# A change to a kernel

A Trainium2 kernel in Tile. Each change is traced through the code before it is run; then its result is given, and at the end why.

## The inputs

From the reference program:

~~~python
D_MODEL = 1024
BATCH = 1
SEQ = 512
DEPTH = 1
N_MEM = 256
BLOCK = 128
FOX_HEADS = 8
FOX_HD = 64
SWA_HEADS = 8
SWA_KV_HEADS = 2
SWA_HD = 64
WINDOW = 128
MEM_HEADS = 4
MEM_HD = 128
N_BRANCH = 3
PEER_HEADS = 8
N_KEYS = 128
N_EXPERTS = N_KEYS * N_KEYS
PEER_QD = 256
PEER_TOPK = 16
PEER_CHUNK = 128
EPS = 1e-6
NEG_INF = -1e30
FOX_W = FOX_HEADS * FOX_HD
SWA_W = SWA_HEADS * SWA_HD
SWA_KV_W = SWA_KV_HEADS * SWA_HD
MEM_W = MEM_HEADS * MEM_HD
IN_WIDTHS = (FOX_W, FOX_W, FOX_W, FOX_HEADS, SWA_W, SWA_KV_W, SWA_KV_W, MEM_W, N_BRANCH * D_MODEL)
IN_COLS = 3 * FOX_W + FOX_HEADS + SWA_W + 2 * SWA_KV_W + MEM_W + N_BRANCH * D_MODEL
kernel_name = 'hybrid_fox_swa_mem_peer_block'
_drawn_inputs = setup_inputs
def setup_inputs(seed: int = 0) -> dict:
    key = jax.random.key(seed)
    ks = jax.random.split(key, 25)
    L = DEPTH
    D = D_MODEL
    def nrm(k, shape, scale):
        return scale * jax.random.normal(k, shape, jnp.float32)
    return {
        'x': nrm(ks[0], (BATCH, SEQ, D), 1.0),
        'mem': nrm(ks[1], (BATCH, N_MEM, D), 1.0),
        'norm1_g': 1.0 + nrm(ks[2], (L, D), 0.02),
        'w_in': nrm(ks[3], (L, D, IN_COLS), D ** -0.5),
        'b_gate': nrm(ks[4], (L, N_BRANCH * D), 0.02),
        'b_forget': 2.0 + nrm(ks[5], (L, FOX_HEADS), 0.5),
        'fox_q_g': 1.0 + nrm(ks[6], (L, FOX_HD), 0.02),
        'fox_k_g': 1.0 + nrm(ks[7], (L, FOX_HD), 0.02),
        'swa_q_g': 1.0 + nrm(ks[8], (L, SWA_HD), 0.02),
        'swa_k_g': 1.0 + nrm(ks[9], (L, SWA_HD), 0.02),
        'swa_sinks': nrm(ks[10], (L, SWA_HEADS), 0.5),
        'mem_norm_g': 1.0 + nrm(ks[11], (L, D), 0.02),
        'w_mem_kv': nrm(ks[12], (L, D, 2 * MEM_W), D ** -0.5),
        'mem_q_g': 1.0 + nrm(ks[13], (L, MEM_HD), 0.02),
        'mem_k_g': 1.0 + nrm(ks[14], (L, MEM_HD), 0.02),
        'w_fox_o': nrm(ks[15], (L, FOX_W, D), FOX_W ** -0.5),
        'w_swa_o': nrm(ks[16], (L, SWA_W, D), SWA_W ** -0.5),
        'w_mem_o': nrm(ks[17], (L, MEM_W, D), MEM_W ** -0.5),
        'w_out': nrm(ks[18], (L, D, D), D ** -0.5),
        'norm2_g': 1.0 + nrm(ks[19], (L, D), 0.02),
        'w_peer_q': nrm(ks[20], (L, D, PEER_HEADS * PEER_QD), D ** -0.5),
        'peer_keys1': nrm(ks[21], (L, PEER_HEADS, N_KEYS, PEER_QD // 2), (PEER_QD // 2) ** -0.5),
        'peer_keys2': nrm(ks[22], (L, PEER_HEADS, N_KEYS, PEER_QD // 2), (PEER_QD // 2) ** -0.5),
        'peer_u': nrm(ks[23], (L, N_EXPERTS, D), D ** -0.5),
        'peer_v': nrm(ks[24], (L, N_EXPERTS, D), (PEER_HEADS * PEER_TOPK) ** -0.5),
    }
def setup_inputs(seed=0):
    import zlib
    import numpy as np
    out = dict(_drawn_inputs(seed))
    spreads = {}
    factors = {'norm1_g': 6.286,
     'b_gate': 8.0,
     'fox_q_g': 8.0,
     'fox_k_g': 8.0,
     'swa_q_g': 8.0,
     'swa_k_g': 8.0,
     'swa_sinks': 105.589,
     'mem_norm_g': 8.0,
     'mem_q_g': 8.0,
     'mem_k_g': 8.0,
     'norm2_g': 47.834}
    for name, (base, spread) in spreads.items():
        noise = np.random.default_rng([zlib.crc32(name.encode()), seed]).standard_normal(out[name].shape)
        drawn = base * np.exp(spread * noise) if base else spread * noise
        out[name] = jnp.asarray(drawn.astype(out[name].dtype))
    for name, factor in factors.items():
        out[name] = (out[name] * factor).astype(out[name].dtype)
    return out
~~~

## The kernel

This version passes the check below. Parts that the changes do not touch are left out, as marked.

~~~python
from contextlib import ExitStack
import concourse.bass as bass
import concourse.tile as tile
from concourse import mybir
from concourse._compat import with_exitstack
F32 = mybir.dt.float32
F32R = mybir.dt.float32r
BF16 = mybir.dt.bfloat16
I32 = mybir.dt.int32
U32 = mybir.dt.uint32
AF = mybir.ActivationFunctionType
OP = mybir.AluOpType
AX = mybir.AxisListType
S, D, NB, KC = 512, 1024, 4, 8
NMEM = 256
EPS = 1e-6
TOPK = 16
PH = 8
NK = 128
NJ = PH * TOPK
NC = 64
GROUPS = ((0,), (1, 2, 3))
BIG = 3
DENSE = (2, 3)
ND = len(DENSE)
TD = 128 * ND
FIRST_U, COVER, DURING, AFTER = 8, 24, 25, 0
PRE_U = 13
KEPT = FIRST_U + COVER
SPILT = (128 - KEPT) // 3
AMONG, UNWEIGHED = 1.0, 14
LAG = FIRST_U + COVER + DURING + AFTER
GA_LATE = 6
URING, URING_V = 6, 3
VFAR = 3
PLAIN_ROWS, V_EARLY = 12, 5
GQ_PARTS = 2
RAW_MORE = 5
STEPS_U = 4
SPARE, STEPS_N = 4, 0.95
AHD = 3
GSPLIT = 4
GT = 4
TG = 32
GK = 4
WSLOT = 4 * 264
AHEAD, ROWS_IN, MORE = 4, 5, 2
UNREAD = 36
LATER = 400
PACE = {"search": 20.0, "choose": 8.0, "rows": 3.5}
EARLY_ROWS, PER_ROW = 183, 4.6
@with_exitstack
def tile_block(ctx: ExitStack, tc: tile.TileContext, t: dict, out: bass.AP):
    nc = tc.nc
    V, A, PE, G = nc.vector, nc.scalar, nc.tensor, nc.gpsimd
    consts = ctx.enter_context(tc.tile_pool(name="consts", bufs=1))
    big = ctx.enter_context(tc.tile_pool(name="big", bufs=1))
    small = ctx.enter_context(tc.tile_pool(name="small", bufs=4))
    psum = ctx.enter_context(tc.tile_pool(name="psum", bufs=2, space=bass.MemoryType.PSUM))
    dram = ctx.enter_context(tc.tile_pool(name="dram", bufs=1, space=bass.MemoryType.DRAM))
    wp = ctx.enter_context(tc.tile_pool(name="wp", bufs=3))
    ep = ctx.enter_context(tc.tile_pool(name="ep", bufs=1, side="right"))
    BANKS = {"mm": 2, "tp": 2, "sc": 2, "tg": 1, "acc": 1}
    mixing, two = ExitStack(), []
    mixed = mixing.enter_context(tc.tile_pool(name="mixed", bufs=1, space=bass.MemoryType.PSUM))
    def bank(tag):
        return (mixed if BANKS[tag] == 1 else psum).tile([128, 512], F32, tag=tag, name=tag, bufs=BANKS[tag])
    side, credit, inside, pace = [iter(())], [0.0], [False], ["search"]
    def pump(part=1.0):
        if inside[0]:
            return
        inside[0] = True
        credit[0] += part * PACE[pace[0]]
        while credit[0] > 0:
            if pace[0] == "search":
                cost = next(side[0], None)
            else:
                with tc.high_priority(-LATER):
                    cost = next(side[0], None)
            if cost is None:
                credit[0] = 0.0
                break
            credit[0] -= cost
        inside[0] = False
    due, share = [0.0], [0.0]
    early, loads = [], [2]
    def load_raw(src, n):
        loads[0] += 1
        pool = early[0] if early and loads[0] % (RAW_MORE + 3) >= 3 else wp
        raw = pool.tile([128, WSLOT], F32, tag="raw", name="raw")
        fill(raw, src, n)
        return raw
    def fill(raw, src, n):
        if len(src.shape) == 3:
            nc.sync.dma_start(raw[:, :n].rearrange("p (c w) -> p c w", c=src.shape[0]), src.rearrange("c p w -> p c w"))
        else:
            nc.sync.dma_start(raw[:, :n], src)
    def load(src, n, w, fetch=None, cast=None):
        pump()
        raw = (fetch or load_raw)(src, n * w)
        hi = wp.tile([128, WSLOT], F32R, tag="whi", name="whi")
        (cast or A.copy)(hi[:, :n * w], raw[:, :n * w])
        return raw[:, :n * w], hi[:, :n * w], n, src.shape[0] if len(src.shape) == 3 else 1
    def rest(loaded, pool):
        raw, hi, n, c = loaded
        w = raw.shape[1]
        lo = wp.tile([128, WSLOT], F32R, tag="wlo", name="wlo")[:, :w]
# ... lines 108 to 115 left out
        return [x.rearrange("p (n w) -> p n w", n=n) for x in (hi, lo)]
    def load_split(src, n, w, pool=None, fetch=None, cast=None):
        return rest(load(src, n, w, fetch, cast), share[0] if pool is None else pool)
    def split(hi, lo, src):
        A.copy(hi, src)
        V.tensor_sub(lo, src, hi.bitcast(F32))
    def mm3(ps, l, r, first=True, last=True):
        (lh, ll), (rh, rl) = l, r
        PE.matmul(ps, lh, rh, start=first, stop=False)
        PE.matmul(ps, lh, rl, start=False, stop=False)
        PE.matmul(ps, ll, rh, start=False, stop=last)
    def small_f(n, tag, bufs=None):
        return small.tile([128, n], F32, tag=tag, name=tag, **({"bufs": bufs} if bufs else {}))
    def wide(tag, nb, dt=F32):
        slot = big.tile([128, (1 if tag == "mg0" else BIG) * D], dt, tag=tag, name=tag)
        return slot[:, :nb * D]
    def by_token(x):
        return x.rearrange("p (b d) -> p b d", d=D)
    def by_k(x):
        return x.rearrange("p (k s) -> p k s", k=KC)
    def chunks(x):
        return [x[:, k] for k in range(x.shape[1])]
    def pair(nb):
        return [by_k(wide(tag, nb, F32R)) for tag in ("hhi", "hlo")]
    xg = by_token(wide("mg0", 1))
    cst = consts.tile([128, 5, 128], F32, name="cst")
# ... lines 142 to 145 left out
    pp = pre.enter_context(tc.tile_pool(name="pp", bufs=2))
    distb = pp.tile([128, 256], BF16, name="distb", bufs=1)
    V.memset(distb, 0.0)
    unread = bank("mm")
    for _ in range(UNREAD):
        PE.matmul(unread[:, :256], distb[:, :128], distb, start=True, stop=True)
    ident, tri, caus, iota, ones = (cst[:, i] for i in range(5))
    gcol = consts.tile([128, 46], F32, name="gcol")
    tc.keep_in_program_order(nc.scalar.dma_start(gcol, t["g_cols"]))
    first_w = []
    for half in range(2):
        first_w.append(wp.tile([128, WSLOT], F32, tag="raw", name="raw"))
# ... lines 158 to 160 left out
    eps = consts.tile([128, 24], F32, name="eps")
    V.memset(eps, EPS)
    mhalf = consts.tile([128, 24], F32, name="mhalf")
    V.memset(mhalf, -0.5)
    def rsqrt_mean(ss, n, size):
        v = small.tile([128, 24], F32, tag="rsv", name="rsv")[:, :n]
        y = small.tile([128, 24], F32, tag="rsy", name="rsy")[:, :n]
        V.scalar_tensor_tensor(v, ss, 1.0 / size, eps[:, :n], op0=OP.mult, op1=OP.add)
        G.tensor_tensor(y, v, mhalf[:, :n], op=OP.pow)
        return y
    def squares(x, dst):
        junk = big.tile([128, D], BF16, tag="junk", name="junk")
        A.activation(junk[:, :x.shape[1]], x, AF.Square, accum_out=dst)
    def new_sums(parts):
        return small.tile([128, BIG, 4], F32, tag="sums", name="sums", bufs=2)[:, :, :parts]
    def factors(sums, nb):
        ss = small_f(BIG, "rss", 2)[:, :nb]
        V.reduce_sum(ss, sums[:, :nb], axis=AX.X)
        return rsqrt_mean(ss, nb, D)
    def diagonals(r, nb):
        dg = small.tile([128, BIG, 128], F32, tag="dg", name="dg", bufs=1)
        for b in range(nb):
            A.activation(dg[:, b], ident, AF.Copy, scale=r[:, b:b + 1])
        return dg
    def turn(xs, g, hi, lo, dg=None, tags=("tp", "sc")):
        w = 128 * len(xs)
        for dc in range(KC):
# ... lines 188 to 195 left out
            if lo:
                V.scalar_tensor_tensor(lo[dc], ps[:, :w], g[:, dc:dc + 1], hi[dc].bitcast(F32),
                                       op0=OP.mult, op1=OP.subtract)
    def norm_t(xs, sums, g, hi, lo, tags=("tp", "sc")):
        turn(xs, g, hi, lo, diagonals(factors(sums, len(xs)), len(xs)), tags)
    xsum = new_sums(2)
# ... lines 202 to 204 left out
    hT = [chunks(by_k(x)) for x in (ep.tile([128, D], F32R, tag="own", name="own"),
                                    pp.tile([128, D], F32R, name="ownlo", bufs=1))]
    norm_t([xg[:, 0]], xsum, g1, *hT, tags=("tp", "sc", "tp", "sc", "tg", "acc", "mm", "tp"))
    identb = consts.tile([128, 128], BF16, name="identb")
    V.tensor_copy(identb, ident)
    hb = consts.tile([128, 24], F32, name="hb")
    nc.sync.dma_start(hb, t["b_gate_cols"])
    hbh = consts.tile([128, 24], F32, name="hbh")
# ... lines 213 to 216 left out
    grow = consts.tile([128, 16], F32, name="grow")
    rows = t["g_rows"]
    nc.sync.dma_start(grow, bass.AP(tensor=rows.tensor, offset=rows.offset, ap=[[0, 128], [1, 16]]))
    b_forget, sinks = grow[:, 0:8], grow[:, 8:16]
    causb = consts.tile([128, 128], BF16, name="causb")
    V.tensor_copy(causb, caus)
    nsink = consts.tile([128, 8], F32, name="nsink")
    V.tensor_scalar(nsink, sinks, -1.0, None, op0=OP.mult)
    slope = pp.tile([128, 8, 128], BF16, name="slope", bufs=1)
    def biases():
        raw = pp.tile([128, 256], F32, tag="sq", name="dist")
        nc.sync.dma_start(raw, t["c_dist"])
        V.tensor_copy(distb, raw)
        for h in range(8):
            tc.keep_in_program_order(A.mul(slope[:, h], ident, 2.0 ** -(h + 1)))
    def gemm_nat(lhs, src, n, nb, use, more=None, fetch=None, cast=None):
# ... lines 233 to 249 left out
    def gemm_plain(lhs, src, n, use, fetch):
        ps = bank("mm")[:, :n]
# ... lines 252 to 261 left out
        use(0, ps)
    def halves(two):
        return two[:, :, :512], two[:, :, 512:]
    def gemm_tr(h, src):
        w = load_split(src, 8, 128)
        ps = bank("mm")[:, :h[0][0].shape[1]]
        for dc in range(KC):
            mm3(ps, (w[0][:, dc], w[1][:, dc]), (h[0][dc], h[1][dc]), dc == 0, dc == KC - 1)
        return ps
    def heads(lhs, src, nb, nh, hd, pad=0, n=None, also=None, fetch=None, cast=None):
        z = pp.tile([128, BIG, 4 * 66], F32, tag="qn", name="qn")
        z = z[:, :nb, :nh * (hd + pad)].rearrange("p b (h d) -> p b h d", h=nh)
        ss = small_f(BIG * 4, "hss")[:, :nb * nh]
        def use(b, ps):
            A.copy(z[:, b, :, :hd], ps[:, :nh * hd].rearrange("p (h d) -> p h d", h=nh))
            sq = pp.tile([128, 256], F32, tag="sq", name="sq")[:, :nh * hd]
            A.square(sq, ps[:, :nh * hd])
            V.reduce_sum(ss[:, b * nh:b * nh + nh], sq.rearrange("p (h d) -> p h d", h=nh), axis=AX.X)
            if also:
                also(b, ps)
# ... lines 282 to 294 left out
        per = 512 // w
# ... lines 296 to 304 left out
    def p_t(p, tiles):
        ps = bank("tp")
        for i in range(tiles):
            PE.transpose(ps[:, i * 128:(i + 1) * 128], p[:, i * 128:(i + 1) * 128], ident)
        pT = pp.tile([128, 512], F32, tag="pT", name="pT")
        A.copy(pT[:, :tiles * 128], ps[:, :tiles * 128])
        return pT
    def new_p():
        return pp.tile([128, 512], F32, tag="p", name="p")
    def new_oT(g):
        return tuple(pp.tile([128, 4, BIG * 128], F32R, tag=n, name=n, bufs=1)[:, :, :128 * len(GROUPS[g])]
                     for n in ("ohi", "olo"))
    def finish(oT, po, den, nh, hd, i0, lb):
        w = nh * hd
        V.reciprocal(den, den)
        o = pp.tile([128, 512], F32, tag="o", name="o", bufs=1)
        V.tensor_mul(o[:, :w].rearrange("p (h d) -> p h d", h=nh), po[:, :w].rearrange("p (h d) -> p h d", h=nh),
                     den[:, :, None].to_broadcast([128, nh, hd]))
        ps = bank("tp")
        for i in range(w // 128):
            PE.transpose(ps[:, i * 128:(i + 1) * 128], o[:, i * 128:(i + 1) * 128], ident)
        dst = slice(i0, i0 + w // 128), slice(lb * 128, (lb + 1) * 128)
        split(oT[0][:, dst[0], dst[1]], oT[1][:, dst[0], dst[1]], ps[:, :w].rearrange("p (u t) -> p u t", t=128))
    sv = pp.tile([128, NB, 128], F32, name="sv", bufs=1)
    skT = pp.tile([128, 1, S], F32, name="skT", bufs=1)
    xf = consts.tile([128, NB, 8], F32, name="xf")
    cum = consts.tile([128, NB, 8], F32, name="cum")
    def urgent(g):
        return tc.high_priority(LATER) if g == 0 else ExitStack()
    def skvf(g, hT):
        bl = GROUPS[g]
        nb = len(bl)
        bs = slice(bl[0], bl[0] + nb)
        def also(b, ps):
            A.copy(sv[:, bl[b]], ps[:, 128:256])
            A.copy(xf[:, bl[b]], ps[:, 256:264])
            with urgent(g):
                V.tensor_add(xf[:, bl[b]], xf[:, bl[b]], b_forget)
        first = dict(fetch=lambda src, n: first_w.pop(0), cast=V.tensor_copy) if g == 0 else {}
        skn = heads(hT, t["w_skvf"], nb, 2, 64, n=264, also=also, **first)
        tr_heads(skT[:, :, bl[0] * 128:(bl[0] + nb) * 128], skn, g_sk,
                 [lambda b: skn[:, b].rearrange("p h d -> p (h d)")])
        ab = small.tile([128, BIG, 8], F32, tag="ab", name="ab", bufs=2)[:, :nb]
        with urgent(g):
            A.activation(ab, xf[:, bs], AF.Abs)
            A.activation(ab, ab, AF.Exp, scale=-1.0)
            A.activation(ab, ab, AF.Ln, bias=1.0)
            V.scalar_tensor_tensor(xf[:, bs], xf[:, bs], 0.0, ab, op0=OP.min, op1=OP.subtract)
            ps = bank("tg")
            for i, b in enumerate(bl):
                for j in range(b):
                    PE.matmul(ps[:, i * 8:i * 8 + 8], ones, xf[:, j], start=j == 0, stop=False)
                PE.matmul(ps[:, i * 8:i * 8 + 8], tri, xf[:, b], start=b == 0, stop=True)
            V.tensor_copy(cum[:, bs].rearrange("p b h -> p (b h)"), ps[:, :nb * 8])
    def memory():
# ... lines 360 to 362 left out
        mT = [chunks(big.tile([128, BIG * D], F32R, tag=tag, name="mT")[:, :KC * NMEM].rearrange(
# ... lines 364 to 373 left out
    mkT = pp.tile([128, 4, NMEM], F32, name="mkT", bufs=1)
    mv = pp.tile([128, 2, 512], F32, name="mv", bufs=1)
    fkT, fv = {}, {}
    def new_q(g):
        return pp.tile([128, 4, BIG * 128], F32, tag="qT", name="qT", bufs=1)[:, :, :128 * len(GROUPS[g])]
    def fox_qkv(g, c, hT):
# ... lines 380 to 382 left out
        if g == 0:
            fkT[c] = pp.tile([128, 4, S], F32, tag="kT", name="kT")
# ... lines 385 to 392 left out
        for i in (c,) if g else ((0, 1) if c == 0 else ()):
            if g == 0:
                fv[i] = pp.tile([128, NB, 256], F32, tag="v", name="v")
# ... lines 396 to 398 left out
        qT = new_q(g)
        tr_heads(qT, qn, g_fq, [lambda b, h=h: qn[:, b, h, :] for h in range(4)])
        return qT
    def fox(g, c, qT, oT):
        kT, v = fkT[c], fv[c]
        for lb, qb in enumerate(GROUPS[g]):
            n = (qb + 1) * 128
            po, den = bank("acc"), small_f(4, "fden")
            for h in range(4):
# ... lines 408 to 412 left out
                V.tensor_reduce(nm, sc[:, :n], axis=AX.X, op=OP.max, negate=True)
                A.activation(p[:, :n], sc[:, :n], AF.Exp, bias=nm, accum_out=den[:, h:h + 1])
                pT = p_t(p, qb + 1)
                for k in range(qb + 1):
                    PE.matmul(po[:, h * 64:(h + 1) * 64], pT[:, k * 128:(k + 1) * 128],
                              v[:, k, h * 64:(h + 1) * 64], start=k == 0, stop=k == qb)
            finish(oT, po, den, 4, 64, 2 * c, lb)
    def window_q(g, hT):
        qT = new_q(g)
        qs = [heads(hT, t["w_nat"][6 + c], len(GROUPS[g]), 4, 64) for c in range(2)]
        for c, qn in enumerate(qs):
            tr_heads(qT[:, 2 * c:2 * c + 2], qn, g_sq,
                     [lambda b, i=i: qn[:, b, 2 * i:2 * i + 2, :].rearrange("p h d -> p (h d)") for i in range(2)])
        return qT
    def window(g, qT, oT):
        for lb, qb in enumerate(GROUPS[g]):
            nt = 2 if qb else 1
            lo, n = 256 - nt * 128, nt * 128
            po, den = bank("acc"), small_f(8, "wden")
            for c in range(4):
                pump(0.5)
                sc = [bank("sc") for _ in range(2)]
                for i in range(2):
                    PE.matmul(sc[i][:, :n], slope[:, c + 4 * i], distb[:, lo:], start=True, stop=False)
                for i in range(2):
                    PE.matmul(sc[i][:, :n], qT[i * 64:i * 64 + 64, c, lb * 128:(lb + 1) * 128],
                              skT[i * 64:i * 64 + 64, 0, (qb + 1) * 128 - n:(qb + 1) * 128],
                              start=False, stop=True)
                nm, es, p = small_f(2, "nm"), small_f(2, "es"), new_p()
                for i in range(2):
                    V.tensor_reduce(nm[:, i:i + 1], sc[i][:, :n], axis=AX.X, op=OP.max, negate=True)
                V.tensor_tensor(nm, nm, nsink[:, c:c + 5:4], op=OP.min)
                V.tensor_sub(es, nm, nsink[:, c:c + 5:4])
                A.activation(es, es, AF.Exp)
                for i in range(2):
                    A.activation(p[:, i * n:(i + 1) * n], sc[i][:, :n], AF.Exp, bias=nm[:, i:i + 1],
# ... lines 449 to 451 left out
                for i in range(2):
                    cols = slice(c * 128 + i * 64, c * 128 + i * 64 + 64)
                    for k in range(nt):
                        PE.matmul(po[:, cols], pT[:, (i * nt + k) * 128:(i * nt + k + 1) * 128],
                                  sv[:, qb - nt + 1 + k, i * 64:i * 64 + 64], start=k == 0, stop=k == nt - 1)
            finish(oT, po, den, 8, 64, 0, lb)
    def memory_q(g, hT):
        qT = new_q(g)
        qs = [heads(hT, t["w_nat"][8 + c], len(GROUPS[g]), 2, 128) for c in range(2)]
        for c, qn in enumerate(qs):
            tr_heads(qT[:, 2 * c:2 * c + 2], qn, g_mq, [lambda b, h=h: qn[:, b, h, :] for h in range(2)])
        return qT
    def recall(g, qT, oT):
        for lb in range(len(GROUPS[g])):
            po, den = bank("acc"), small_f(4, "fden")
            for i in range(2):
                pump(0.5)
                sc = bank("sc").rearrange("p (g k) -> p g k", g=2)
                nm, p = small_f(2, "nm"), new_p()
                for j in range(2):
                    PE.matmul(sc[:, j], qT[:, 2 * i + j, lb * 128:(lb + 1) * 128], mkT[:, 2 * i + j, :],
                              start=True, stop=True)
                V.tensor_reduce(nm, sc, axis=AX.X, op=OP.max, negate=True)
                for j in range(2):
                    A.activation(p[:, j * 256:(j + 1) * 256], sc[:, j], AF.Exp, bias=nm[:, j:j + 1],
                                 accum_out=den[:, 2 * i + j:2 * i + j + 1])
                pT = p_t(p, 4)
                for j in range(2):
                    h = 2 * i + j
                    for k in range(2):
                        PE.matmul(po[:, h * 128:(h + 1) * 128], pT[:, (2 * j + k) * 128:(2 * j + k + 1) * 128],
                                  mv[:, k, h * 128:(h + 1) * 128], start=k == 0, stop=k == 1)
            finish(oT, po, den, 4, 128, 0, lb)
    def new_g(w):
        return pp.tile([128, BIG * 128], F32, tag="g", name="g", bufs=KC)[:, :w]
    def gates(g, i, hT, ccs=range(4)):
        gs = []
        for cc in ccs:
            c0 = 8 * i + 2 * cc
            if len(GROUPS[g]) == 1:
                bias = pp.tile([128, 256], F32, tag="sq", name="bias")
                for c in range(2):
                    A.activation(bias[:, c * 128:(c + 1) * 128], ident, AF.Copy, scale=hb[:, c0 + c:c0 + c + 1])
                gs.append(new_g(256))
                gemm_nat(hT, halves(t["w_tr"][c0:c0 + 2]), 256, 1,
                         lambda b, ps: A.activation(gs[-1], ps, AF.Tanh, scale=0.5), more=bias)
                continue
            for c in range(2):
                ps = gemm_tr(hT, t["w_tr"][c0 + c])
                gs.append(new_g(ps.shape[1]))
                A.activation(gs[-1], ps, AF.Tanh, bias=hbh[:, c0 + c:c0 + c + 1], scale=0.5)
        return gs
    def branch(grp, i, merged, oT, gs):
        def gated(dst, g, ps):
            if i == 0:
                V.scalar_tensor_tensor(dst, g, 1.0, ps, op0=OP.add, op1=OP.mult)
            else:
                V.scalar_tensor_tensor(g, g, 1.0, ps, op0=OP.add, op1=OP.mult)
                V.tensor_add(dst, dst, g)
        for cc in range(4):
            wo = load_split(t["w_o"][4 * i + cc], 4, 256)
            if len(GROUPS[grp]) == 1:
                ps = bank("mm")[:, :256]
                for kc in range(4):
                    mm3(ps, (oT[0][:, kc, :], oT[1][:, kc, :]), (wo[0][:, kc], wo[1][:, kc]), kc == 0, kc == 3)
                gated(merged[:, cc * 256:(cc + 1) * 256], gs[cc], ps)
                continue
            for c in range(2):
                ps = bank("mm")[:, :oT[0].shape[2]]
                cols = slice(c * 128, c * 128 + 128)
                for kc in range(4):
                    mm3(ps, (wo[0][:, kc, cols], wo[1][:, kc, cols]), (oT[0][:, kc, :], oT[1][:, kc, :]),
                        kc == 0, kc == 3)
                gated(by_k(merged)[:, 2 * cc + c], gs[2 * cc + c], ps)
    def rows_in_psum():
        mixing.close()
        pool = ctx.enter_context(tc.tile_pool(name="two", bufs=1, space=bass.MemoryType.PSUM))
        two.append(pool.tile([128, D], F32, name="two"))
        assert done[0] >= NJ
        share[0] = 1.0
    def mixers(g, hT):
        nb = len(GROUPS[g])
        skvf(g, hT)
        oT = new_oT(g)
        qT = fox_qkv(g, 0, hT)
        if g == 0:
            memory()
            biases()
        fox(g, 0, qT, oT)
        qT = fox_qkv(g, 1, hT)
        fox(g, 1, qT, oT)
        merged = wide(f"mg{g}", nb)
        gs = gates(g, 0, hT)
        qT = window_q(g, hT)
        branch(g, 0, merged, oT, gs)
        oT = new_oT(g)
        window(g, qT, oT)
        gs = gates(g, 1, hT)
        qT = memory_q(g, hT)
        branch(g, 1, merged, oT, gs)
        oT = new_oT(g)
        recall(g, qT, oT)
        if g:
            rows_in_psum()
        gs = gates(g, 2, hT)
        if g == 0:
            get_x()
        branch(g, 2, merged, oT, gs)
        mT = [by_k(ep.tile([128, D], F32, tag="own", name="own"))] if nb == 1 else pair(nb)
        if nb == 1:
            for q in range(2):
                ps = bank("tp")
                for i in range(4):
                    PE.transpose(ps[:, i * 128:(i + 1) * 128], merged[:, (4 * q + i) * 128:(4 * q + i + 1) * 128], ident)
                ps, dst = ps.rearrange("p (k s) -> p k s", k=4), slice(4 * q, 4 * q + 4)
                A.activation(mT[0][:, dst], ps, AF.Copy, scale=0.5)
        else:
            for ct, src in enumerate(chunks(by_k(merged))):
                A.activation(mT[0][:, ct], src, AF.Copy, scale=0.5)
                V.scalar_tensor_tensor(mT[1][:, ct], src, 0.5, mT[0][:, ct].bitcast(F32),
                                       op0=OP.mult, op1=OP.subtract)
        mT = [chunks(x) for x in mT]
        x1, sums = by_token(wide(f"mg{g}", nb)), new_sums(4)
        for c in range(4):
            xs = [new_g(256) for _ in range(nb)]
            cols = slice(c * 256, c * 256 + 256)
            for lb, b in enumerate(GROUPS[g]):
                nc.sync.dma_start(xs[lb], t["x"][b * 128:(b + 1) * 128, cols])
            def use(b, ps):
                V.tensor_add(x1[:, b, cols], xs[b], ps)
                squares(x1[:, b, cols], sums[:, b, c:c + 1])
            if nb == 1:
                gemm_plain(mT[0], t["w_out"][c], 256, use, load_raw)
            else:
                gemm_nat(mT, t["w_out"][c], 256, nb, use)
        return x1, sums
    x1, gate, acts, eidx, chosen, h2n = {}, {}, {}, {}, {}, {}
    rstd = ep.tile([128, NB], F32, name="rstd")
    for b in (0, 1):
        eidx[b] = ep.tile([128, NJ], I32, name=f"eidx{b}")
        acts[b] = ep.tile([128, NJ], F32, name=f"acts{b}")
    gates_of = [ep.tile([128, len(bl), TOPK, PH], F32, name=f"gate{g}") for g, bl in enumerate(GROUPS)]
    for g, bl in enumerate(GROUPS):
        for i, b in enumerate(bl):
            gate[b] = gates_of[g][:, i].rearrange("p s h -> p (s h)")
            if b in DENSE:
                chosen[b] = [ep.tile([128, NJ], F32, name=f"e{i}_{b}") for i in (1, 2)]
    class Found:
        def __init__(self, pool, nb):
            self.ids = [pool.tile([128, nb, PH, TOPK], U32, name=f"ids{i}") for i in range(2)]
            self.best = pool.tile([128, nb, PH, TOPK], F32, name="best")
            self.pos = pool.tile([128, nb, PH, TOPK], U32, name="pos")
    ROWS = ((0, 1, 16, 0), (1, 3, 8, 16), (4, 4, 4, 40), (8, 8, 1, 56))
    def search(qq, h2T, f, nb, fetch=None):
        def top16(v, i, src, n):
            tmp = qq.tile([128, 128], F32, tag="tmp", name="tmp")
            V.max(v[:, 0:8], src)
            V.max_index(i[:, 0:8], v[:, 0:8], src)
            V.match_replace(tmp[:, :n], v[:, 0:8], src, -3.0e38)
            V.max(v[:, 8:16], tmp[:, :n])
            V.max_index(i[:, 8:16], v[:, 8:16], tmp[:, :n])
        pairs = {}
        def candidates(v12):
            cand = qq.tile([128, nb, NC], F32, tag="cand", name="cand")
            for i0, ni, nj, c0 in ROWS:
                G.tensor_tensor(cand[:, :, c0:c0 + ni * nj].rearrange("p b (i j) -> p b i j", j=nj),
                                v12[:, :, 0, i0:i0 + ni, None].to_broadcast([128, nb, ni, nj]),
                                v12[:, :, 1, None, :nj].to_broadcast([128, nb, ni, nj]), op=OP.add)
            return cand
        def top_pairs(h):
            if h not in pairs:
                return
            cand = pairs.pop(h)
            for b in range(nb):
                top16(f.best[:, b, h], f.pos[:, b, h], cand[:, b], NC)
                yield 1.2
        def scores(h):
            s = []
            keys = qq.tile([128, 2, NK], F32, tag="keys", name="keys")
            nc.sync.dma_start(keys, t["keysT"][:, 2 * h:2 * h + 2])
            qp = qq.tile([128, 2, 128 * nb], F32, tag="qp", name="qp")
# ... lines 633 to 643 left out
            for half in range(2):
# ... lines 645 to 648 left out
                sc = qq.tile([128, nb, NK], F32, tag="s", name="s", bufs=2 * (deep + 1))
# ... lines 650 to 654 left out
        for h in range(PH):
# ... lines 656 to 658 left out
            v12 = qq.tile([128, nb, 2, TOPK], F32, tag="v12", name="v12")
# ... lines 660 to 666 left out
    def weigh(pool, f, g):
        nb = len(GROUPS[g])
        ex = pool.tile([128, nb, PH, TOPK], F32, name="ex")
        V.tensor_sub(ex, f.best, f.best[:, :, :, 0:1].to_broadcast([128, nb, PH, TOPK]))
        for b in range(nb):
            bf = ex[:, b].rearrange("p h s -> p (h s)")
            A.activation(bf, bf, AF.Exp, scale=rstd[:, GROUPS[g][b]:GROUPS[g][b] + 1])
        yield 0.4
        den = small.tile([128, BIG * PH], F32, tag="gden", name="gden", bufs=1)[:, :nb * PH]
        dv = den.rearrange("p (b h) -> p b h", b=nb)
        V.reduce_sum(dv, ex, axis=AX.X)
        V.reciprocal(den, den)
        for b in range(nb):
            V.tensor_mul(gates_of[g][:, b].rearrange("p s h -> p h s"), ex[:, b],
                         dv[:, b, :, None].to_broadcast([128, PH, TOPK]))
        yield 1.0
    def iota_of(pool):
        x = pool.tile([128, TOPK * NJ // 2], F32, name="iota_k")
        nc.sync.dma_start(x, t["c_iota_k"])
        return x.bitcast(BF16).rearrange("p (k s) -> p k s", k=TOPK)
    def choose(bp, f, lb, iota_k, dst):
        def new(tag, dt=F32):
            return bp.tile([128, PH, TOPK], dt, tag=tag, name=tag)
        sh, p3, p2, ri, rj = new("sh", U32), new("p3"), new("p2"), new("ri"), new("rj")
        V.tensor_scalar(sh, f.pos[:, lb], 3, None, op0=OP.logical_shift_right)
        V.tensor_scalar(p3, sh, -1.0, 0.0, op0=OP.add, op1=OP.max)
        V.tensor_scalar(sh, f.pos[:, lb], 2, None, op0=OP.logical_shift_right)
        V.tensor_copy(p2, f.pos[:, lb])
        yield 0.6
        V.scalar_tensor_tensor(p3, sh, -6.0, p3, op0=OP.add, op1=OP.max)
        V.scalar_tensor_tensor(ri, p2, -48.0, p3, op0=OP.add, op1=OP.max)
        yield 0.4
        V.tensor_scalar(rj, ri, 4.0, 24.0, op0=OP.mult, op1=OP.add)
        V.tensor_scalar(p3, ri, 8.0, 8.0, op0=OP.mult, op1=OP.add)
        V.scalar_tensor_tensor(rj, ri, 16.0, rj, op0=OP.mult, op1=OP.min)
        yield 0.6
        V.scalar_tensor_tensor(rj, ri, 48.0, rj, op0=OP.add, op1=OP.min)
        V.tensor_tensor(rj, rj, p3, op=OP.min)
        V.tensor_sub(rj, p2, rj)
        for i, r in enumerate((ri, rj)):
            yield 0.6
            rb = bp.tile([128, TOPK, PH], BF16, tag="rb", name="rb")
            V.tensor_copy(rb, r.rearrange("p h s -> p s h"))
            idb = bp.tile([128, TOPK, PH], BF16, tag="idb", name="idb")
            V.tensor_copy(idb, f.ids[i][:, lb].rearrange("p h k -> p k h"))
            hot = bp.tile([128, TOPK, TOPK, PH], BF16, tag="hot", name="hot")
            hv = hot.rearrange("p k s h -> p k (s h)")
            V.tensor_tensor(hv, rb.rearrange("p s h -> p (s h)")[:, None, :].to_broadcast([128, TOPK, NJ]),
                            iota_k, op=OP.is_equal)
            yield 1.6
            V.tensor_tensor(hot, hot, idb[:, :, None, :].to_broadcast([128, TOPK, TOPK, PH]), op=OP.mult)
            yield 1.4
            for n in (8, 4, 2):
                V.tensor_add(hv[:, :n], hv[:, :n], hv[:, n:2 * n])
            V.tensor_add(dst[i], hv[:, 0], hv[:, 1])
            yield 1.4
    def numbers_of(pool, f, lb, b, iota_k):
        g2r = pool.tile([128, D], F32, name="g2r")
        row = t["g2_row"]
        nc.sync.dma_start(g2r, bass.AP(tensor=row.tensor, offset=row.offset, ap=[[0, 128], [1, D]]))
        e = [pool.tile([128, NJ], F32, tag=f"e{i}", name=f"e{i}") for i in range(2)]
        yield from choose(pool, f, lb, iota_k, e)
        V.scalar_tensor_tensor(e[0], e[0], float(NK), e[1], op0=OP.mult, op1=OP.add)
        V.tensor_copy(eidx[b], e[0])
        if b == 0:
            h2n[0] = h2n[1] = ep.tile([128, D], F32, tag="own", name="own")
        V.scalar_tensor_tensor(h2n[b], x1[b], rstd[:, b:b + 1], g2r, op0=OP.mult, op1=OP.mult)
        yield 1.3
    JOBS = [(b, tab, j) for b in (0, 1) for tab in "uv" for j in range(NJ)]
    known, issued, done, ahead, flying, rpool = [2 * NJ], [0], [0], [AHEAD], {}, []
    begun_v = set()
    def step(apart=False):
        while issued[0] < min(known[0], done[0] + ahead[0] + 1):
# ... lines 740 to 742 left out
            if ahead[0] > AHEAD and n % (ROWS_IN + MORE) >= ROWS_IN:
                r = wp.tile([128, WSLOT], F32, tag="raw", name="row")[:, :D]
            else:
                r = rpool[0].tile([128, D], F32, tag="row", name="row", bufs=ROWS_IN)
            G.indirect_dma_start(out=r, out_offset=None, in_=t["peer_" + tab],
                                 in_offset=bass.IndirectOffsetOnAxis(ap=eidx[b][:, j:j + 1], axis=0))
            flying[n] = r
        n = done[0]
        done[0] += 1
        b, tab, j = JOBS[n]
        r, c = flying.pop(n), slice(j, j + 1)
        if tab == "u" and b and j == 0:
            A.copy(two[0], h2n[b])
        if tab == "u" and apart:
            G.tensor_tensor(r, r, h2n[b], op=OP.mult)
            A.activation(r, r, AF.Copy, accum_out=acts[b][:, c])
        elif tab == "u":
            scr = big.tile([128, D], BF16, tag="junk", name="scr")
            tc.keep_in_program_order(
                V.scalar_tensor_tensor(scr, r, 1.0, two[0] if b else h2n[b], op0=OP.mult, op1=OP.mult,
                                       accum_out=acts[b][:, c]))
        elif apart:
            tc.keep_in_program_order(A.activation(r, r, AF.Copy, scale=acts[b][:, c]))
            G.tensor_tensor(x1[b], x1[b], r, op=OP.add)
        elif not two:
            tc.keep_in_program_order(
                V.scalar_tensor_tensor(x1[b], r, acts[b][:, c], x1[b], op0=OP.mult, op1=OP.add))
        elif b not in begun_v:
            begun_v.add(b)
            tc.keep_in_program_order(V.tensor_scalar(two[0], r, acts[b][:, c], None, op0=OP.mult))
        else:
            tc.keep_in_program_order(
                V.scalar_tensor_tensor(two[0], r, acts[b][:, c], two[0], op0=OP.mult, op1=OP.add))
        if j == NJ - 1:
            if tab == "u":
                A.activation(acts[b], acts[b], AF.Gelu)
                V.tensor_mul(acts[b], acts[b], gate[b])
            else:
                V.tensor_add(x1[b], x1[b], two[0])
    def beside():
        kept = ExitStack()
        f = Found(kept.enter_context(tc.tile_pool(name="ia", bufs=1, side="right")), 1)
        with tc.tile_pool(name="qa", bufs=2, side="right") as qq:
            h2T = chunks(qq.tile([128, KC, 128], F32, name="aT", bufs=1))
            turn([x1[0]], g2, h2T, None)
            V.tensor_copy(rstd[:, 0:1], factors(sums, 1))
            yield 0.0
            lent, turns = by_token(wide("mg1", BIG)), [0]
            def fetch(src, n):
                i = turns[0] % (BIG + 1)
                turns[0] += 1
                raw = lent[:, i] if i < BIG else qq.tile([128, D], F32, tag="raw", name="raw", bufs=1)
                fill(raw, src, n)
                return raw
            yield from search(qq, h2T, f, 1, fetch)
        pace[0] = "choose"
        share[0] = 0.0
        with tc.tile_pool(name="ca", bufs=1, side="right") as pool:
            iota_k = iota_of(pool)
            yield from weigh(pool, f, 0)
            yield from numbers_of(pool, f, 0, 0, iota_k)
        kept.close()
        pace[0], share[0] = "rows", 0.0
        credit[0] += 20.0
        rpool.append(ctx.enter_context(tc.tile_pool(name="rows", bufs=1, side="right")))
        while done[0] < EARLY_ROWS:
            step()
            yield 1.4
    later = []
    def get_x():
        xg, xsum = by_token(wide("mg1", BIG)), new_sums(1)
        for lb, b in enumerate(GROUPS[1]):
            nc.sync.dma_start(xg[:, lb], t["x"][b * 128:(b + 1) * 128])
            squares(xg[:, lb], xsum[:, lb])
        hT = [chunks(x) for x in pair(BIG)]
        norm_t([xg[:, b] for b in range(BIG)], xsum, g1, *hT)
        later.append(hT)
    with tc.tile_pool(name="ra", bufs=RAW_MORE, side="right") as ra:
        early.append(ra)
        xb, sums = mixers(0, hT)
        early.pop()
    x1[0] = xb[:, 0]
    hT, = later
    side[0] = beside()
    next(side[0])
    share[0] = 0.5
    xb, sums = mixers(1, hT)
    side[0] = iter(())
    for lb, b in enumerate(GROUPS[1]):
        x1[b] = xb[:, lb]
    pre.close()
    dp = ctx.enter_context(tc.tile_pool(name="dp", bufs=2))
    build = ExitStack()
    found = build.enter_context(tc.tile_pool(name="ib", bufs=1))
    gq, acc, late, v_raw, u_raw = {}, {}, [], {}, {}
    soon = dp.tile([128, LAG + 1 - GA_LATE, TD], F32, name="ga", bufs=1)
    def ga(k):
        return ga_run(k, 1)[:, 0]
    def ga_run(k, n):
        s, edge = k % (LAG + 1), LAG + 1 - GA_LATE
        return soon[:, s:min(s + n, edge)] if s < edge else late[0][:, s - edge:min(s - edge + n, GA_LATE)]
    def fetch_u(k):
        if k < PRE_U:
            u_raw[k] = soon[:, 4 * k:4 * k + 4].rearrange("p a b -> p (a b)")
            tc.keep_in_program_order(nc.sync.dma_start(u_raw[k], t["uT"][k]))
            return
        s = (k - PRE_U) % URING if k < LAG else (k - LAG + 1 + (LAG - 1 - PRE_U) % URING) % URING_V
# ... lines 850 to 858 left out
    def fetch_u_to(k):
        while u_next[0] <= min(k, NK - 1):
            fetch_u(u_next[0])
            u_next[0] += 1
    def split_u(k):
        return k > LAG
    def dense_u(k):
# ... lines 866 to 868 left out
        if split_u(k):
            if k % 2:
                hi, lo = (gp[0].tile([128, D], F32R, tag=tag, name=tag, bufs=1) for tag in ("uhi", "ulo"))
# ... lines 872 to 884 left out
        ps = bank("mm")
# ... lines 886 to 891 left out
    h2f = chunks(dp.tile([128, KC, TD], F32, tag="h2f", name="h2f", bufs=1))
    halves_u = []
    k_u, share[0] = 0, 0.0
    with tc.tile_pool(name="qb", bufs=2) as qq:
# ... lines 896 to 914 left out
    cp = build.enter_context(tc.tile_pool(name="cp", bufs=1))
    ctx.enter_context(tc.manual_schedule(engines={mybir.EngineType.Pool, mybir.EngineType.DVE, mybir.EngineType.PE}))
    gd = [dram.tile([128, NK // GK, 128 // TG, GK * TG], F32, name=f"gd{i}") for i in range(ND)]
# ... lines 918 to 922 left out
    def turn_block(i):
        ps = turned
        b = DENSE[i]
        for k, src in enumerate((*chosen[b], gate[b])):
            PE.transpose(ps[:, k * 128:(k + 1) * 128], src, ident)
        eT = sp.tile([128, 3, 128], F32, tag="eT", name="eT", bufs=2)
        A.copy(eT.rearrange("p a b -> p (a b)"), ps[:, :384])
        slots[i] = eT
    def tokens(n):
        i, q = divmod(n, 128 // GT)
        return i, q * GT, slice(q * GT, (q + 1) * GT)
    def build_sides(n):
        i, _, ts = tokens(n)
        eT = slots[i]
        o = sp.tile([128, 2, GT, NK], F32, tag="o", name="o", bufs=AHD + 1)
        V.tensor_tensor(o, numbers[:, None, None, :].to_broadcast([128, 2, GT, NK]),
                        eT[:, :2, ts, None].to_broadcast([128, 2, GT, NK]), op=OP.is_equal)
        for u in range(GT):
            A.activation(o[:, 0, u], o[:, 0, u], AF.Copy, scale=eT[:, 2, ts.start + u:ts.start + u + 1])
        sides[n] = o
    def spread(n):
        i, t0, _ = tokens(n)
        o = sides.pop(n)
        if t0 % TG == 0:
            stage[0] = [wp.tile([128, WSLOT], F32, tag=tag, name="st")[:, :SPILT * TG].rearrange(
                "p (k t) -> p k t", t=TG) for tag in (("whi", "wlo") * 3)[n // (TG // GT) % 2 * 3:][:3]]
        ps = bank("sc").rearrange("p (t k) -> p t k", t=4)
# ... lines 950 to 962 left out
    def get_gates(k, part):
        k -= k % GK
        if not KEPT <= k < NK or not 0 <= part < GQ_PARTS:
            return
        if part == 0:
            gq["raw"] = gp[0].tile([128, ND, 128 // TG, GK * TG], F32, tag="gq", name="gq")
            gq[k] = gq["raw"].rearrange("p i g (k t) -> p (i g) k t", k=GK)
        n = ND * (128 // TG) // GQ_PARTS
        i, g = divmod(part * n, 128 // TG)
        tc.keep_in_program_order(
            nc.sync.dma_start(gq["raw"][:, i, g:g + n].rearrange("p g k -> p (g k)"),
                              gd[i][:, k // GK, g:g + n].rearrange("p g k -> p (g k)")))
    def fetch_v(k):
        if k < NK:
            pool, n = (gp[0], 1) if k % SPARE == SPARE - 1 else (wp, None)
            tag = "last" if n else "raw"
            raw = pool.tile([128, D if n else WSLOT], F32, tag=tag, name=tag, **({"bufs": n} if n else {}))
            v_raw[k] = raw[:, :D]
            nc.sync.dma_start(v_raw[k], t["peer_v"][k * NK:(k + 1) * NK])
    def operands(k):
# ... lines 983 to 996 left out
        ah = gp[0].tile([128, TD], F32R, tag="ah", name="ah")
        al = gp[0].tile([128, TD], F32R, tag="al", name="al")
        A.copy(ah, a)
        hi = wp.tile([128, WSLOT], F32R, tag="whi", name="whi")[:, :D]
# ... lines 1001 to 1005 left out
    def dense_v(k, w, ah, al):
        if k == 0:
            tags = ["tp", "tp", "sc", "sc"]
            for i in range(ND):
                for hf in range(2):
                    acc[i, hf] = bank(tags.pop())
        for i in range(ND):
            tok = slice(i * 128, i * 128 + 128)
            for hf in range(2):
                d = slice(hf * 512, hf * 512 + 512)
                mm3(acc[i, hf], (ah[:, tok], al[:, tok]), (w[0][:, d], w[1][:, d]), k == 0, k == NK - 1)
    NBAT = ND * 128 // GT
    PER = 128 // GT
# ... lines 1019 to 1033 left out
    lp = ctx.enter_context(tc.tile_pool(name="late", bufs=1))
    late.append(lp.tile([128, GA_LATE, TD], F32, name="late"))
    spreading = ExitStack()
    sp = spreading.enter_context(tc.tile_pool(name="sp", bufs=1))
# ... lines 1038 to 1057 left out
        for _ in range(STEPS_U):
# ... lines 1059 to 1064 left out
    for _ in tile_u or ():
        pass
    share[0] = 0.0
    spreading.close()
    gp = [ctx.enter_context(tc.tile_pool(name="gp", bufs=2))]
# ... lines 1070 to 1080 left out
    halves_u.append(dp.tile([128, 2, D], F32R, tag="h2f", name="u2", bufs=1))
# ... lines 1082 to 1106 left out
def _layout(i):
# ... lines 1108 to 1110 left out
    def chunks(w, width):
        k, n = w.shape
        return np.ascontiguousarray(
            w.reshape(k // 128, 128, n // width, width).transpose(2, 1, 0, 3)).reshape(n // width, 128, -1)
    def halves(w, width):
        return np.stack([chunks(w[:512], width), chunks(w[512:], width)], axis=1)
# ... lines 1117 to 1141 left out
    def col(v, n):
        return np.concatenate([v] * n + [np.ones(128 - n * len(v), f)])[:, None]
# ... lines 1144 to 1158 left out
    def words(v):
        half = (v.astype(f).view(np.uint32) >> 16).astype(np.uint16)
        return np.tile(half.view(f)[None], (128, 1))
# ... lines 1162 to 1164 left out
def kernel(**inputs):
# ... lines 1166 to 1170 left out
    for name, a in _layout(inputs).items():
        arrays[f"in_{name}_dram"] = a
        aps[name] = nc.dram_tensor(f"in_{name}_dram", a.shape, mybir.dt.from_np(a.dtype), kind="ExternalInput").ap()
    res = nc.dram_tensor("out_0_dram", (S, D), F32, kind="ExternalOutput").ap()
# ... lines 1175 to 1179 left out
~~~

## The check

Each version is built for the chip and then run in the instruction-level simulator with its race detector on. The run must end, and the outputs must be finite and agree with the reference within bounds. A version can fail by a data race, a semaphore race, a deadlock, NaN or inf, wrong values, a read of memory that it has not written, or a refusal by the build. The simulator fills memory that was never written with NaN and refuses most reads of bytes that still belong to an earlier tile. Tile gives a tile its slot at its first write; tiles of one tag take their slots in the order in which the code first writes them, while other ready work may be reordered; a deadlock over slots is found when the kernel is built.

## Change 1, to the kernel above

~~~diff
--- before.py
+++ after.py
@@ -47,8 +47,8 @@
 AHEAD, ROWS_IN, MORE = 4, 5, 2
 UNREAD = 36
 LATER = 400
-PACE = {"search": 20.0, "choose": 8.0, "rows": 3.5}
-EARLY_ROWS, PER_ROW = 183, 4.6
+PACE = {"search": 20.0, "choose": 8.0, "rows": 4.0}
+EARLY_ROWS, PER_ROW, SHARED = 203, 4.6, 0.67
 @with_exitstack
 def tile_block(ctx: ExitStack, tc: tile.TileContext, t: dict, out: bass.AP):
     nc = tc.nc
@@ -60,11 +60,31 @@
     dram = ctx.enter_context(tc.tile_pool(name="dram", bufs=1, space=bass.MemoryType.DRAM))
     wp = ctx.enter_context(tc.tile_pool(name="wp", bufs=3))
     ep = ctx.enter_context(tc.tile_pool(name="ep", bufs=1, side="right"))
-    BANKS = {"mm": 2, "tp": 2, "sc": 2, "tg": 1, "acc": 1}
-    mixing, two = ExitStack(), []
-    mixed = mixing.enter_context(tc.tile_pool(name="mixed", bufs=1, space=bass.MemoryType.PSUM))
+    alone, two, phase, asked = ExitStack(), [], [0], [0]
+    more_banks = alone.enter_context(tc.tile_pool(name="alone", bufs=1, space=bass.MemoryType.PSUM))
     def bank(tag):
-        return (mixed if BANKS[tag] == 1 else psum).tile([128, 512], F32, tag=tag, name=tag, bufs=BANKS[tag])
+        pool, n = psum, 2
+        if tag == "sc":
+            asked[0] += 1
+            other = asked[0] % 2
+            n = 1
+            if phase[0] == 0 and other:
+                pool, tag = more_banks, "sd"
+            elif phase[0] == 2 and other:
+                tag = "acc"
+        elif tag == "tg":
+            if phase[0] == 0:
+                pool, n = more_banks, 1
+            else:
+                tag = "tp"
+        elif tag == "acc":
+            n = 1
+        return pool.tile([128, 512], F32, tag=tag, name=tag, bufs=n)
+    def rows_in_psum():
+        alone.close()
+        pool = ctx.enter_context(tc.tile_pool(name="two", bufs=1, space=bass.MemoryType.PSUM))
+        two.append(pool.tile([128, D], F32, name="two"))
+        phase[0] = 1
     side, credit, inside, pace = [iter(())], [0.0], [False], ["search"]
     def pump(part=1.0):
         if inside[0]:
@@ -431,7 +451,7 @@
             po, den = bank("acc"), small_f(8, "wden")
             for c in range(4):
                 pump(0.5)
-                sc = [bank("sc") for _ in range(2)]
+                sc = [bank("sc"), bank("tp" if g else "sc")]
                 for i in range(2):
                     PE.matmul(sc[i][:, :n], slope[:, c + 4 * i], distb[:, lo:], start=True, stop=False)
                 for i in range(2):
@@ -523,12 +543,6 @@
                     mm3(ps, (wo[0][:, kc, cols], wo[1][:, kc, cols]), (oT[0][:, kc, :], oT[1][:, kc, :]),
                         kc == 0, kc == 3)
                 gated(by_k(merged)[:, 2 * cc + c], gs[2 * cc + c], ps)
-    def rows_in_psum():
-        mixing.close()
-        pool = ctx.enter_context(tc.tile_pool(name="two", bufs=1, space=bass.MemoryType.PSUM))
-        two.append(pool.tile([128, D], F32, name="two"))
-        assert done[0] >= NJ
-        share[0] = 1.0
     def mixers(g, hT):
         nb = len(GROUPS[g])
         skvf(g, hT)
@@ -551,8 +565,6 @@
         branch(g, 1, merged, oT, gs)
         oT = new_oT(g)
         recall(g, qT, oT)
-        if g:
-            rows_in_psum()
         gs = gates(g, 2, hT)
         if g == 0:
             get_x()
@@ -728,8 +740,7 @@
         yield from choose(pool, f, lb, iota_k, e)
         V.scalar_tensor_tensor(e[0], e[0], float(NK), e[1], op0=OP.mult, op1=OP.add)
         V.tensor_copy(eidx[b], e[0])
-        if b == 0:
-            h2n[0] = h2n[1] = ep.tile([128, D], F32, tag="own", name="own")
+        h2n[b] = ep.tile([128, D], F32, tag="own", name="own") if b else two[0]
         V.scalar_tensor_tensor(h2n[b], x1[b], rstd[:, b:b + 1], g2r, op0=OP.mult, op1=OP.mult)
         yield 1.3
     JOBS = [(b, tab, j) for b in (0, 1) for tab in "uv" for j in range(NJ)]
@@ -759,14 +770,11 @@
         elif tab == "u":
             scr = big.tile([128, D], BF16, tag="junk", name="scr")
             tc.keep_in_program_order(
-                V.scalar_tensor_tensor(scr, r, 1.0, two[0] if b else h2n[b], op0=OP.mult, op1=OP.mult,
+                V.scalar_tensor_tensor(scr, r, 1.0, two[0], op0=OP.mult, op1=OP.mult,
                                        accum_out=acts[b][:, c]))
         elif apart:
             tc.keep_in_program_order(A.activation(r, r, AF.Copy, scale=acts[b][:, c]))
             G.tensor_tensor(x1[b], x1[b], r, op=OP.add)
-        elif not two:
-            tc.keep_in_program_order(
-                V.scalar_tensor_tensor(x1[b], r, acts[b][:, c], x1[b], op0=OP.mult, op1=OP.add))
         elif b not in begun_v:
             begun_v.add(b)
             tc.keep_in_program_order(V.tensor_scalar(two[0], r, acts[b][:, c], None, op0=OP.mult))
@@ -802,7 +810,7 @@
             yield from weigh(pool, f, 0)
             yield from numbers_of(pool, f, 0, 0, iota_k)
         kept.close()
-        pace[0], share[0] = "rows", 0.0
+        pace[0], share[0] = "rows", SHARED
         credit[0] += 20.0
         rpool.append(ctx.enter_context(tc.tile_pool(name="rows", bufs=1, side="right")))
         while done[0] < EARLY_ROWS:
@@ -823,11 +831,13 @@
         early.pop()
     x1[0] = xb[:, 0]
     hT, = later
+    rows_in_psum()
     side[0] = beside()
     next(side[0])
     share[0] = 0.5
     xb, sums = mixers(1, hT)
     side[0] = iter(())
+    phase[0], share[0] = 2, 0.0
     for lb, b in enumerate(GROUPS[1]):
         x1[b] = xb[:, lb]
     pre.close()
~~~

### Trace

1. The diff, hunk by hunk.
- Constants: `PACE["rows"]` 3.5 to 4.0, `EARLY_ROWS` 183 to 203, new `SHARED = 0.67`.
- `bank`: pool `mixed` becomes `alone` (tags "sd", "tg"); in `psum` "sc" and "acc" get 1 slot, "mm" and "tp" keep 2. `rows_in_psum` moves up, loses its assert, sets `phase[0] = 1`.
- `window`: for group 1 the second score bank is tag "tp".
- The call of `rows_in_psum` inside `mixers` is removed.
- `numbers_of`: `h2n[0]` is `two[0]` (PSUM, [128, 1024] fp32); `h2n[1]` is a new "own" tile.
- `step`: u rows without `apart` always read `two[0]`; the SBUF accumulation branch is removed.
- `beside`: `share[0] = SHARED` in the rows stage.
- Main: `rows_in_psum()` before `beside()`; `phase[0], share[0] = 2, 0.0` after `mixers(1, hT)`.

2. Does PSUM fit? Pool `psum`: mm 2 + tp 2 + sc 1 + acc 1 = 6 banks. Phase 0 adds sd 1 + tg 1, total 8. After `alone.close()`, `two` is 1024 × 4 = 4096 bytes, 2 banks, total 8. The Trainium skill, "PSUM — Partial Sum Buffer", gives 8 banks of 2 KiB per partition, so both totals fit exactly. Each tag is asked with one count: "tg" mapped to "tp" keeps n = 2, "sc" mapped to "acc" keeps n = 1.

3. Phase 0. `bank("sc")` alternates: asked 1 gives "sd", 2 gives "sc". In `window(0)` the two calls are consecutive, so one lands in each tag, whatever the parity. The first `norm_t` uses tags tp, sc, tp, sc, tg, acc, mm, tp, which become tp, sd, tp, sc, tg, acc, mm, tp: each has a slot. `alone` closes after `mixers(0)`, which includes `get_x`; from then on no call reaches `more_banks`.

4. Phase 1, "tp" in `window(1)`: can three "tp" tiles wait on each other? For c = 0: `sc[1]` takes slot A. Its readers are the `tensor_reduce` and the Exp into `p`. The `ps` of `p_t` takes slot B and needs only `p`. For c = 1, `sc[1]` takes A, freed by the Exp of c = 0; the transposes take B, freed by `A.copy(pT...)`. After c = 3, `finish` takes A once the last Exp is done. Every release precedes the next request in program order. `skvf(1)` takes its "tg" bank from "tp", with writes and `V.tensor_copy(cum...)` adjacent.

5. Phase 1, "sc" with one slot. `window(1)` holds one "sc" tile per c, `recall` one per i, `fox` one per head in the printed lines. `turn` in `beside` runs tags tp, sc alternately, each evacuated within its `dc` trip. The side stream enters through `pump`: `pump(0.5)` stands before the `bank("sc")` calls in `window` and `recall`, so it falls between tiles. The bank use of `scores` and the head of the `fox` loop are left out. A cycle needs a tile still accessed, by a read or a write, at or after the first write of a later tile of its tag; the printed lines hold none.

6. `h2n[0] = two[0]`, operand legality. `V.scalar_tensor_tensor(h2n[b], x1[b], rstd[:, b:b + 1], g2r, ...)` writes fp32 to PSUM from two SBUF tensors: a 4-byte write, allowed for VectorE. The u step reads `r` (SBUF) and `two[0]` (PSUM): one PSUM tensor input, the limit that the same skill page gives. The v steps read `r` and `two[0]` and write `two[0]`; the final `V.tensor_add(x1[b], x1[b], two[0])` has one PSUM input. No matmul writes `two`, so written-bits play no part.

7. Can GpSimd meet PSUM? `G.tensor_tensor(r, r, h2n[b])` runs with `apart` on u jobs. Block 0's u jobs are n = 0 to 127. `beside` calls `step()` without `apart`. The removed `assert done[0] >= NJ` held two thirds into `mixers(1)` at pace 3.5, and pace 4.0 gives 4.0 / 1.4 = 2.86 steps per pump against 2.5. So jobs 0 to 127 are all issued by `beside`, and on u jobs `apart` meets only b = 1, whose `h2n[1]` is SBUF. The `apart` v branch touches `r` and `x1[b]`, both SBUF.

8. The life of `two[0]`, by job. `numbers_of` writes all 1024 columns before `rpool` opens, so n = 0 reads written data. n = 0, 64, 127 read it. n = 128 is (0, "v", 0): `0 not in begun_v`, so `V.tensor_scalar(two[0], r, acts[b][:, c], ...)` overwrites it, after 128 reads that Tile tracks on the same tile. n = 129 to 202 accumulate in `beside`; n = 203 to 255 follow in the later code. At n = 255 `x1[0] += two[0]`. The rows that the removed branch added directly into `x1[0]` now go through `two[0]`; each of the 128 is still added once. At n = 256, `A.copy(two[0], h2n[1])` overwrites after that add. `two` is opened before `next(side[0])`, so `two[0]` exists when `numbers_of` names it.

9. Tag "own" (pool `ep`, 1 slot). Order of first writes: `hT` hi of group 0, `mT` of group 0, then `h2n[1]`. `mT` is last read in `gemm_plain` of `mixers(0)`. `numbers_of` for b = 1 allocates and fully writes the third tile later, and `h2n[0]` no longer occupies the slot. The sharing of one tile by both blocks is gone, with no reader left on a released tile.

10. Phase 2, `dense_v` at k = 0: pops sc, sc, tp, tp. The two "sc" calls have opposite parity, giving one "sc" and one "acc"; with two "tp" the four long-lived accumulators hold four distinct banks, while `dense_u` keeps "mm". `spread` alternates "sc" and "acc", one tile per call, and `spreading.close()` comes before. Since `two` and those four leave only "mm", the layout equals the earlier one in count. The allocation of `turned` is left out; were it an "sc" tile held across `spread`, one slot would not do, but `turn_block` writes it repeatedly while `spread` cycled two "sc" slots, which a held tile of that tag would already have blocked on the second request.

11. `share[0]`. It reaches `rest` as a fraction through `load_split`; values 0.0, 0.5 and 1.0 were in use, and `rest` works on `raw`, `hi`, `lo`, all SBUF. Its deciding lines are left out. The reset to 0.0 after `mixers(1)` anticipates `k_u, share[0] = 0, 0.0`.

12. `EARLY_ROWS` 203 is below `known[0] = 256`; with `ahead` 4 the fetches reach n = 207, all block 0, whose `eidx[0]` is written. If `mixers(1)` ends before 203, the loop is dropped by `side[0] = iter(())` with `done` and `flying` intact. The later step counts are left out; a higher `done` only leaves them fewer jobs.

13. Weighing. No certain fault appears. The riskiest new access is the overwrite of `two[0]` at n = 128 after its use as `h2n[0]`, closed by the `begun_v` branch standing after job 127 on a tracked tile. The remaining possibilities are a slot deadlock on the single "sc" bank or the shared "tp" in unseen lines, then later steps running ahead of `known`. The version is expected to pass.

Verdict before the run: it passes the check (chance of passing: 66 in 100).

### Result

The version passed the check. It also gave the right result on a Trainium2 chip.

## Why change 1 passed

A near version failed with a data race:

~~~text
PsumBankConflict: PSUM bank conflict (core 0): PE WRITE(sd_1429) and the earlier PE WRITE(sd_1429) both use PSUM bank 6, partitions 0-31, and nothing orders them: the earlier instruction is PE instruction #705 and engine PE is only synchronized with PE instructions through #685. PSUM collision: two Tensor Engine matmuls from different row tiles (stationary operands at SBUF partitions 0 and 64, tiling mode 64x128) write the same PSUM bank quadrant (partitions 0-127 and 0-127) without ordering. The PE array runs different row tiles of one tiling mode concurrently; on trn2 this is NRT error 1004 (PSUM_COLLISION) at 4 or more fp32 columns per matmul and silently wrong sums at 1-2 columns.
[cut]
~~~

From that version to this one:

~~~diff
--- before.py
+++ after.py
@@ -452,18 +452,19 @@
             for c in range(4):
                 pump(0.5)
-                ps = bank("sc")
-                sc = [ps[:, i * n:(i + 1) * n] for i in range(2)]
+                sc = [bank("sc"), bank("tp" if g else "sc")]
                 for i in range(2):
-                    PE.matmul(sc[i], slope[:, c + 4 * i], distb[:, lo:], start=True, stop=False)
-                    PE.matmul(sc[i], qT[i * 64:i * 64 + 64, c, lb * 128:(lb + 1) * 128],
+                    PE.matmul(sc[i][:, :n], slope[:, c + 4 * i], distb[:, lo:], start=True, stop=False)
+                for i in range(2):
+                    PE.matmul(sc[i][:, :n], qT[i * 64:i * 64 + 64, c, lb * 128:(lb + 1) * 128],
                               skT[i * 64:i * 64 + 64, 0, (qb + 1) * 128 - n:(qb + 1) * 128],
                               start=False, stop=True)
                 nm, es, p = small_f(2, "nm"), small_f(2, "es"), new_p()
-                V.tensor_reduce(nm, ps[:, :2 * n].rearrange("p (i k) -> p i k", i=2), axis=AX.X, op=OP.max, negate=True)
+                for i in range(2):
+                    V.tensor_reduce(nm[:, i:i + 1], sc[i][:, :n], axis=AX.X, op=OP.max, negate=True)
                 V.tensor_tensor(nm, nm, nsink[:, c:c + 5:4], op=OP.min)
                 V.tensor_sub(es, nm, nsink[:, c:c + 5:4])
                 A.activation(es, es, AF.Exp)
                 for i in range(2):
-                    A.activation(p[:, i * n:(i + 1) * n], sc[i], AF.Exp, bias=nm[:, i:i + 1],
+                    A.activation(p[:, i * n:(i + 1) * n], sc[i][:, :n], AF.Exp, bias=nm[:, i:i + 1],
                                  accum_out=den[:, 2 * c + i:2 * c + i + 1])
                 V.tensor_add(den[:, 2 * c:2 * c + 2], den[:, 2 * c:2 * c + 2], es)
~~~

The fragile place is the pair of score matmuls in `window`. Their stationary operands `qT[i * 64:i * 64 + 64, c, ...]` start at partitions 0 and 64, so they are different row tiles. The Trainium skill, "PSUM — Partial Sum Buffer", gives the rule: different row tiles may not write one bank at the same time, and software must keep them apart. The message states the same rule.

In phase 1 "sc" has one slot, which cannot serve two live tiles. The line `sc = [bank("sc"), bank("tp" if g else "sc")]` still yields two banks: "sd" and "sc" for group 0, "sc" and "tp" for group 1. The earlier kernel had two "sc" slots for this.

The near version took one `ps = bank("sc")` and cut it into column ranges `ps[:, i * n:(i + 1) * n]`. The message names two PE writes into `sd_1429`, bank 6, from partitions 0 and 64 in mode 64x128, which are the `qT` matmuls for i = 0 and 1, the only 64-row operands in the lines that differ. Tag "sd" exists only in phase 0, so this is group 0. The detector does not count queue order on PE as separating them.

The trace in hindsight. The forecast was right. Steps 3 and 4 decided it: the two score tiles of `window` land in different tags. The trace checked this only for slot deadlock and never named the row-tile rule that makes two banks necessary here, where no wait or explicit drain stands between the two matmuls.

Two details are false, and neither touches the verdict. Step 12 is off by one: the last `step()` in `beside` starts with `done[0]` = 202 and fetches while `issued[0]` < 202 + 4 + 1 = 207, so the fetches reach n = 206, still block 0. The closing argument of step 10 does not hold: with two "sc" slots a held tile would have left `spread` one slot to reuse, so the earlier kernel does not rule out that tag for `turned`.

Several steps rested on left-out lines or a guess: step 5 (`scores`, `turn`), step 7 (the later `apart` calls, inferred from a removed assert), step 10 (the tag of `turned`), step 11 (`rest`), step 12 (later step counts). The pass settles these doubts: the build found no slot cycle and refused no operand, and the chip run gave the right result.

To carry over. When a change cuts the slots of a PSUM tag, find the matmuls of one tiling mode whose stationary operands start at different partitions (here 0 and 64) and check that each still gets its own bank, or that a wait or an explicit drain orders them. Disjoint columns of one bank do not separate row tiles.
